# A change to a kernel

A Trainium2 kernel in raw Bass for eight cores. Each change is traced through the code before it is run; then its result is given, and at the end why.

## The inputs

From the reference program:

~~~python
D_MODEL = 1024
BATCH = 1
SEQ = 512
DEPTH = 1
GRID_W = 64
CTX_LEN = 256
N_HEADS = 8
QK_NOPE_DIM = 128
ROPE_DIM = 64
V_HEAD_DIM = 128
QK_HEAD_DIM = QK_NOPE_DIM + ROPE_DIM
Q_LORA_RANK = 256
KV_LORA_RANK = 128
ROPE_BASE = 10000.0
ATTN_SCALE = QK_HEAD_DIM ** -0.5
Q_BLOCK = 128
POOL_WINDOWS = (2, 4, 8, 16)
POOL_GROUPS = 4
POOL_WIDTH = D_MODEL
POOL_GROUP_DIM = POOL_WIDTH // POOL_GROUPS
N_BRANCHES = 2
KV_IN = KV_LORA_RANK + ROPE_DIM
Q_OFF = KV_IN
POOL_OFF = Q_OFF + Q_LORA_RANK
GATE_OFF = POOL_OFF + POOL_WIDTH
IN_WIDTH = GATE_OFF + N_BRANCHES * D_MODEL
PEER_HEADS = 8
N_KEYS = 128
N_EXPERTS = N_KEYS * N_KEYS
PEER_QDIM = 256
PEER_HALF = PEER_QDIM // 2
PEER_TOPK = 16
TOKEN_CHUNK = 128
EPS = 1e-6
kernel_name = "hybrid_mla_pool_peer_dit_block"
_drawn_inputs = setup_inputs
def setup_inputs(seed: int = 0) -> dict:
    key = jax.random.key(seed)
    ks = jax.random.split(key, 22)
    f32 = jnp.float32
    def nrm(k, shape, scale):
        return jax.random.normal(k, shape, f32) * scale
    def gain(k, shape):
        return 1.0 + 0.1 * jax.random.normal(k, shape, f32)
    return {
        "x": nrm(ks[0], (BATCH, SEQ, D_MODEL), 1.0),
        "c": nrm(ks[1], (BATCH, D_MODEL), 1.0),
        "ctx": nrm(ks[2], (BATCH, CTX_LEN, D_MODEL), 1.0),
        "c_ctx": nrm(ks[3], (D_MODEL,), 1.0),
        "w_ada": nrm(ks[4], (DEPTH, D_MODEL, 6 * D_MODEL), 0.5 * D_MODEL ** -0.5),
        "b_ada": nrm(ks[5], (DEPTH, 6 * D_MODEL), 0.01),
        "g_mix_pre": gain(ks[6], (DEPTH, D_MODEL)),
        "g_mix_post": gain(ks[7], (DEPTH, D_MODEL)),
        "g_ffn_pre": gain(ks[8], (DEPTH, D_MODEL)),
        "g_ffn_post": gain(ks[9], (DEPTH, D_MODEL)),
        "w_in": nrm(ks[10], (DEPTH, D_MODEL, IN_WIDTH), D_MODEL ** -0.5),
        "g_q_lora": gain(ks[11], (DEPTH, Q_LORA_RANK)),
        "w_uq": nrm(ks[12], (DEPTH, Q_LORA_RANK, N_HEADS * QK_HEAD_DIM), Q_LORA_RANK ** -0.5),
        "g_kv_lora": gain(ks[13], (DEPTH, KV_LORA_RANK)),
        "w_ukv": nrm(ks[14], (DEPTH, KV_LORA_RANK, N_HEADS * (QK_NOPE_DIM + V_HEAD_DIM)), KV_LORA_RANK ** -0.5),
        "w_pool": nrm(ks[15], (DEPTH, POOL_GROUPS, POOL_GROUP_DIM, POOL_GROUP_DIM), POOL_GROUP_DIM ** -0.5),
        "pool_scale": gain(ks[16], (DEPTH, POOL_WIDTH)),
        "w_out": nrm(ks[17], (DEPTH, D_MODEL, D_MODEL), D_MODEL ** -0.5),
        "peer_wq": nrm(ks[18], (DEPTH, D_MODEL, PEER_HEADS * PEER_QDIM), D_MODEL ** -0.5),
        "peer_keys": nrm(ks[19], (DEPTH, 2, N_KEYS, PEER_HALF), PEER_HALF ** -0.5),
        "peer_u": nrm(ks[20], (DEPTH, N_EXPERTS, D_MODEL), D_MODEL ** -0.5),
        "peer_v": nrm(ks[21], (DEPTH, N_EXPERTS, D_MODEL), D_MODEL ** -0.5),
    }
def setup_inputs(seed=0):
    import zlib
    import numpy as np
    out = dict(_drawn_inputs(seed))
    spreads = {}
    factors = {'g_q_lora': 3.154}
    for name, (base, spread) in spreads.items():
        noise = np.random.default_rng([zlib.crc32(name.encode()), seed]).standard_normal(out[name].shape)
        drawn = base * np.exp(spread * noise) if base else spread * noise
        out[name] = __import__('jax').numpy.asarray(drawn.astype(out[name].dtype))
    for name, factor in factors.items():
        out[name] = (out[name] * factor).astype(out[name].dtype)
    return out
~~~

## The kernel

This version passes the check below. Parts that the changes do not touch are left out, as marked.

~~~python
import concourse.bass as bass
from concourse import mybir
from contextlib import ExitStack
F32 = mybir.dt.float32
U32 = mybir.dt.uint32
ALU = mybir.AluOpType
ACT = mybir.ActivationFunctionType
AX = mybir.AxisListType
CORES = 8
P = 128
D = 1024
KC = D // P
# ... lines 13 to 17 left out
OWN = T // CORES
PAD = 8
SPAN = OWN + 2 * PAD
MINE = slice(PAD, PAD + OWN)
H = 8
# ... lines 23 to 26 left out
SCALE = float(QDIM) ** -0.5
WINDOWS = (2, 4, 8, 16)
PH = 8
HG = PH // 2
NK = 128
TOPK = 16
SLOTS = HG * TOPK
EPS = 1e-6
CHUNK = 2 * D
# ... lines 36 to 50 left out
for _k, _w in TABLES.items():
    TAB_AT[_k] = _n
    _n += _w
NTAB = _n
SAME = {"iota": TOPK, "inv_count": len(WINDOWS) * OWN, "inside": SPAN}
SAME_AT = {}
_n = 0
for _k, _w in SAME.items():
    SAME_AT[_k] = _n
    _n += _w
NSAME = _n
# ... lines 62 to 68 stand in the diff
        name, _, n = item.partition("*")
        for _ in range(int(n or 1)):
            stream.append((name, seen.get(name, 0), "dve" if name == "ada_rows" else "pe"))
            seen[name] = seen.get(name, 0) + 1
    return stream
STREAM = _stream()
AT = {(n, i): at for at, (n, i, _) in enumerate(STREAM)}
# ... lines 76 to 86 stand in the diff
class Steps:
    def __init__(self, eng, sem):
        self.eng, self.sem, self.n = eng, sem, 0
    def add(self, ins):
        ins.then_inc(self.sem, 1)
        self.n = self.n + 1
    def sync(self):
        self.eng.wait_ge(self.sem, self.n)
    def link(self, ins):
        self.add(ins)
        self.sync()
def build(nc, a, out):
    ctx = ExitStack()
    with ctx:
        arena_bytes = nc.sbuf_bytes_remaining // 64 * 64
        ctx.enter_context(nc.sbuf_tensor("arena", [P, arena_bytes // 4], F32))
# ... lines 103 to 115 left out
        sb = Region(0)
# ... lines 117 to 145 left out
        o_rs = sb("o_rs", [P, 1])
# ... lines 147 to 151 left out
        idx = sb("idx", [P, SLOTS], U32)
        dot = sb("dot", [P, SLOTS])
        gel = sb("gel", [P, SLOTS])
        gate = sb("gate", [P, HG, TOPK])
        gsum = sb("gsum", [P, HG])
        grec = sb("grec", [P, HG])
# ... lines 158 to 192 left out
        RING_AT = sb.at
        sb = Region(p_t_start)
# ... lines 195 to 198 left out
        sb = Region(silu_bc_start)
# ... lines 200 to 206 left out
        sb = Region(START)
# ... lines 208 to 211 left out
        sb = Region(kv_start)
# ... lines 213 to 217 left out
        sb = Region(EARLY)
# ... lines 219 to 222 left out
        sb = Region(EARLY)
# ... lines 224 to 228 left out
        q_t = [sb(f"q_t{b}", [P, 2, P]) for b in range(2)]
        s_sb = [sb(f"s_sb{b}", [P, 2, NK]) for b in range(HG)]
        s_work = sb("s_work", [P, 2, NK])
        cand = sb("cand", [P, TOPK, TOPK])
        cand_work = sb("cand_work", [P, TOPK * TOPK])
        cand8 = sb("cand8", [P, 8, 8])
        top = sb("top", [P, 2, TOPK])
        top_i = sb("top_i", [P, 2, TOPK], U32)
        best = sb("best", [P, TOPK])
        pos = sb("pos", [P, TOPK], U32)
        pos_half = sb("pos_half", [P, 2, TOPK], U32)
# ... lines 240 to 252 stand in the diff
        RING = (arena_bytes - RING_AT) // (4 * CHUNK)
        ring = [sb(f"ring{b}", [P, CHUNK]) for b in range(RING)]
        ps = ctx.enter_context(nc.psum_tensor("ps", [P, 8, 512], F32))
        def bank(n, w=512):
            return ps[:, n, 0:w]
        def banks2(n, w):
            return ps[:, n:n + 2, :].rearrange("p a b -> p (a b)")[:, 0:w]
        def tiles(n, w=OWN):
            return ps[:, n, 0:KC * w].rearrange("p (k t) -> p k t", t=w)
        def col(name, n=0):
            return cols[:, COL_AT[name] + n:COL_AT[name] + n + 1]
# ... lines 264 to 269 left out
        def chunk(name, i, parts):
            w = a[name].shape[2]
            return ring[AT[name, i] % RING][:, 0:w].rearrange("p (a b) -> p a b", a=parts)
        def sem(name):
            return ctx.enter_context(nc.semaphore(name))
# ... lines 275 to 279 left out
        ring_in = [sem(f"ring_in{b}") for b in range(RING)]
        rows_in = [sem(f"rows_in{b}") for b in range(RING)]
        pe_used, dve_used, v_used = sem("pe_used"), sem("dve_used"), sem("v_used")
        dve_step, act_step, pool_step = sem("dve_step"), sem("act_step"), sem("pool_step")
# ... lines 284 to 308 left out
            sem, ("gates_ready", "gp_ready", "mrg_tok_ready", "mrg_turned", "mrg_ready"))
        y_tok_ready, y_turned = sem("y_tok_ready"), sem("y_turned")
        y_sq_ready, y_sum_done, y_std_ready, x_mid_ready = map(
            sem, ("y_sq_ready", "y_sum_done", "y_std_ready", "x_mid_ready"))
        xm_part_ready = sem("xm_part_ready")
        xm_sq_ready, xm_sum_done, xm_std_ready = map(sem, ("xm_sq_ready", "xm_sum_done", "xm_std_ready"))
        hf_ready, hf_turned, hf_tok_ready = sem("hf_ready"), sem("hf_turned"), sem("hf_tok_ready")
        q_tok_ready, q_turned = sem("q_tok_ready"), sem("q_turned")
        late_in, silu_gate_ready, gate_rows_done = map(sem, ("late_in", "silu_gate_ready", "gate_rows_done"))
        gate_in = [sem(f"gate_in{n}") for n in range(len(ENDS))]
        gcol_ready, gdiag_ready, final_rows_done, final_rows_ready = map(
# ... lines 320 to 328 stand in the diff
            sem, ("o_sq_ready", "o_sum_done", "o_std_ready", "out_ready", "out_stored"))
        NCH = len(STREAM)
        def wait_free(eng, at):
            before = at - RING
            if before < 0:
                return
            if before >= NCH:
                eng.wait_ge(v_used, before - NCH + 1)
            else:
                eng.wait_ge(pe_used if STREAM[before][2] == "pe" else dve_used, _use_count(before))
        def wait_chunk(eng, name, i):
            at = AT[name, i]
            eng.wait_ge(ring_in[at % RING], 16 * (at // RING + 1))
        def wait_used(eng, name, i):
            eng.wait_ge(pe_used, _use_count(AT[name, i]))
        block = ctx.enter_context(nc.Block())
        @block.sync
        def _(sp):
            for at, (name, i, _) in enumerate(STREAM):
                if at == 1:
                    sp.dma_start(w_kv[:, :, :], a["w_kv"]).then_inc(kv_w_in, 16)
                if at in X_BEFORE:
                    b = X_BEFORE.index(at)
                    sp.dma_start(x_t[:, 2 * b:2 * b + 2, :].rearrange("p k t -> p (k t)"), a["x_t"][b]).then_inc(x_in[b], 16)
# ... lines 353 to 360 stand in the diff
        def _(pool):
            step = Steps(pool, pool_step)
            g = nc.gpsimd
            g.memset(ones[:, :], 1.0).then_inc(ones_ready, 1)
            pool.wait_ge(ones_ready, 1)
            g.affine_select(ident[:, :], ones[:, :], pattern=[[-1, P]], compare_op=ALU.is_equal, fill=0.0, base=0,
                            channel_multiplier=1).then_inc(ident_ready, 1)
            g.memset(silu[:, :, :], 0.0).then_inc(silu_cleared, 1)
            for i in range(4):
                pool.wait_ge(x_in[i], 16)
            step.link(g.tensor_copy(x_own[:, :, :], x_t[:, :, MINE]))
# ... lines 372 to 376 left out
            step.link(g.tensor_tensor(h_in[:, :, :], h_own[:, :, :], inside, ALU.mult))
            step.link(g.tensor_tensor(win[0][:, :, 1:SPAN], h_in[:, :, 0:SPAN - 1], h_in[:, :, 1:SPAN], ALU.add))
            lo, hi, sh, cur = 1, SPAN, 1, 0
            for n in range(len(WINDOWS)):
                step.link(g.tensor_tensor(h_pool[:, n, :, :], win[cur][:, :, MINE],
                                          inv[:, n, :].unsqueeze(1).to_broadcast([P, KC, OWN]), ALU.mult))
                g.tensor_tensor(h_pool[:, n, :, :], h_pool[:, n, :, :], h_in[:, :, MINE],
                                ALU.subtract).then_inc(h_pool_ready, 1)
                if n < len(WINDOWS) - 1:
                    nl, nh = lo + sh, hi - sh
                    step.link(g.tensor_tensor(win[1 - cur][:, :, nl:nh], win[cur][:, :, nl - sh:nh - sh],
                                              win[cur][:, :, nl + sh:nh + sh], ALU.add))
                    lo, hi, sh, cur = nl, nh, 2 * sh, 1 - cur
            pool.wait_ge(gates_ready, 2)
            pool.wait_ge(rows_copied, 2)
            g.tensor_tensor(gates[:, 1, :], gates[:, 1, :], scale_row[:, :], ALU.mult).then_inc(gp_ready, 1)
            for s in range(SLOTS):
                at = NCH + s
                if s == SLOTS // 2:
                    pool.wait_ge(gcol_ready, 2)
                    g.tensor_copy(silu_gate[:, :, :], silu[:, :, 0:1].to_broadcast([P, KC, OWN])).then_inc(silu_gate_ready, 1)
                    g.tensor_tensor(gcol_diag[:, :, :], ident[:, :].unsqueeze(1).to_broadcast([P, KC, P]),
                                    gcol_ffn[:, :].unsqueeze(2).to_broadcast([P, KC, P]), ALU.mult).then_inc(gdiag_ready, 1)
# ... lines 400 to 433 stand in the diff
            f = nc.scalar.activation
            act.dma_start(small[:, :], a["small"]).then_inc(small_in, 16)
            act.dma_start(same_rows[0:2, :], a["rows"]).then_inc(rows_loaded, 16)
            act.wait_ge(ones_ready, 1)
            f(spare[:, 0:1], ones[:, 0:1], ACT.Silu)
            act.wait_ge(small_turned, 1)
            act.wait_ge(silu_cleared, 1)
            f(silu[:, :, 0:2], bank(6, SMALL_N).rearrange("p (k s) -> p k s", s=2), ACT.Silu).then_inc(silu_ready, 1)
            f(cols[:, :], ps[:, 6, SMALL_N:SMALL_N + NCOLS], ACT.Copy).then_inc(cols_ready, 1)
            f(spare[:, 1:2], ones[:, 0:1], ACT.Sqrt)
# ... lines 444 to 477 left out
            for at in (0, QUARTER):
                f(shift_kv[at:at + 1, 0:LAT], ps[at:at + 1, 2, 2 * KV_W:2 * KV_W + LAT], ACT.Copy).then_inc(shift_kv_ready, 1)
                f(shift_kv[at:at + 1, LAT:], ps[at:at + 1, 3, 2 * KV_W:2 * KV_W + ROPE], ACT.Copy).then_inc(shift_kv_ready, 1)
# ... lines 481 to 549 left out
            act.dma_start(late_rows[0:2, :], a["late_rows"]).then_inc(late_in, 16)
            for s in range(SLOTS):
# ... lines 552 to 555 left out
                if s == SLOTS - 8:
                    act.wait_ge(final_rows_done, 1)
                    f(x_mid_tok[:, :], bank(4), ACT.Copy).then_inc(final_rows_ready, 1)
                    f(gcol_row[:, :], bank(5), ACT.Copy).then_inc(final_rows_ready, 1)
            f(spare[:, 2:3], col("eps"), ACT.Sqrt)
            for side, done, n in ((0, acc_left, 1), (1, v_used, SLOTS)):
                act.wait_ge(done, n)
                w = slice(side * D // 4, (side + 1) * D // 4)
                f(y_sq.rearrange("p k t -> p (k t)")[:, w], bank(2 + side, D // 4), ACT.Square,
                  accum_out=o_ss[:, side:side + 1]).then_inc(o_sq_ready, 1)
# ... lines 566 to 568 left out
        def _(dve):
# ... lines 570 to 591 left out
            def mod_rows(i):
                if i == 0:
                    dve.wait_ge(silu_row_ready, 1)
                wait_chunk(dve, "ada_rows", i)
                rows = chunk("ada_rows", i, 2)
                for n in range(2):
                    m = BLOCKS[2 * i + n]
                    ins = v.scalar_tensor_tensor(out=rows[:, n, :], in0=rows[:, n, :], scalar=1.0, in1=silu_row[:, :],
                                                 op0=ALU.mult, op1=ALU.mult, accum_out=modf_raw[:, m:m + 1])
                    if n == 0:
                        step.add(ins)
                    else:
                        ins.then_inc(dve_used, 1)
            dve.wait_ge(cols_ready, 1)
            for k in range(KC):
                dve.wait_ge(mod_done, k + 1)
                both = bada[:, 0:2 * KC].rearrange("p (w k) -> p w k", w=2)[:, :, k:k + 1].to_broadcast([P, 2, 2])
                v.tensor_tensor(modc[:, k, :, :], ps[:, 7, 0:4].rearrange("p (w s) -> p w s", w=2),
                                both, ALU.add).then_inc(mod_copied, 1)
                dve.wait_ge(mod_copied, k + 1)
                v.tensor_scalar(a_mix[:, k, :], modc[:, k, 1, :], 1.0, col("g_mix_pre", k),
                                ALU.add, ALU.mult).then_inc(a_mix_ready, 1)
                dve.wait_ge(a_mix_ready, k + 1)
                dve.wait_ge(kv_w_in, 16)
                for s in range(2):
                    v.tensor_scalar(w_kva[:, k, s, :], w_kv[:, k, :], a_mix[:, k, s:s + 1], None,
                                    ALU.mult).then_inc(w_kva_ready, 1)
# ... lines 619 to 623 left out
                if k == KC - 2:
                    dve.wait_ge(x_std_ready, 1)
                    step.link(v.reciprocal(own_rs[:, :], x_std[:, 0:SPAN]))
                    v.tensor_tensor(h_own[:, :, :], x_t[:, :, 0:SPAN], own_rs[:, :].unsqueeze(1).to_broadcast([P, KC, SPAN]),
                                    ALU.mult).then_inc(xn_ready, 1)
# ... lines 629 to 631 left out
            v.reciprocal(x_rs[:, :], ps[:, 1, C:C + KT]).then_inc(x_rs_ready, 1)
            step.link(v.tensor_scalar(gq_scaled[:, :], colv("g_q"), SCALE, None, ALU.mult))
            mod_rows(3)
            def mod_vector(n):
                dve.wait_ge(dve_used, 4 * n + 4)
                step.sync()
                at = slice(n * KC, (n + 1) * KC)
                step.link(v.tensor_tensor(modf[:, at], modf_raw[:, at], bada[:, (2 + n) * KC:(3 + n) * KC], ALU.add))
# ... lines 640 to 642 left out
            for n in range(KT // 2):
                v.tensor_tensor(kv_sb[:, 2 * n:2 * n + 2, :], bank(2 + n, 2 * KV_W).rearrange("p (a w) -> p a w", w=KV_W),
                                x_rs[:, 2 * n:2 * n + 2].unsqueeze(2).to_broadcast([P, 2, KV_W]),
                                ALU.mult).then_inc(kv_copied, 1)
# ... lines 647 to 652 left out
            for half in range(2):
                step.add(v.tensor_tensor(pairs(rot_a[:, :, :])[:, :, :, half, :],
                                         pairs(kv_sb[:, 0:LT, LAT:])[:, :, :, half, :], cos, ALU.mult))
            for half in range(2):
                step.add(v.tensor_tensor(pairs(rot_b[:, :, :])[:, :, :, half, :],
                                         pairs(kv_sb[:, 0:LT, LAT:])[:, :, :, 1 - half, :],
                                         pairs(sin)[:, :, :, half, :], ALU.mult))
            dve.wait_ge(kv_std_ready, 1)
            step.link(v.reciprocal(kv_rs[:, :], kv_std[:, :]))
            v.tensor_tensor(ckvn[:, :, :], kv_sb[:, :, 0:LAT], kv_rs[:, :].unsqueeze(2).to_broadcast([P, KT, LAT]),
                            ALU.mult).then_inc(ckvn_ready, 1)
            dve.wait_ge(cq_std_ready, 1)
            step.link(v.reciprocal(tok_rs[:, :], tok_std[:, :]))
            for k in range(2):
                v.scalar_tensor_tensor(out=cqn[:, k, :], in0=ps[:, 1, k * OWN:(k + 1) * OWN], scalar=gq_scaled[:, k:k + 1],
                                       in1=tok_rs[:, :], op0=ALU.mult, op1=ALU.mult).then_inc(cqn_ready, 1)
# ... lines 669 to 678 left out
            for half in range(2):
                step.add(v.tensor_tensor(pairs(qr_swap[:, :, :])[:, :, :, half, :], pairs(raw)[:, :, :, 1 - half, :],
                                         pairs(sin)[:, :, :, half, :], ALU.mult))
            for half in range(2):
                step.add(v.tensor_tensor(pairs(qr_tok[:, :, :])[:, :, :, half, :], pairs(raw)[:, :, :, half, :], cos, ALU.mult))
# ... lines 684 to 688 left out
            v.tensor_scalar(q_lat[:, :], bank(0), col("g_kv"), None, ALU.mult).then_inc(q_lat_ready, 1)
# ... lines 690 to 693 left out
            def norm_rows(qt):
                dve.wait_ge(exp_ready, qt + 1)
                step.link(v.reciprocal(rinv[:, qt:qt + 1], rsum[:, qt:qt + 1]))
                v.tensor_scalar(prob[qt][:, :], prob[qt][:, :], rinv[:, qt:qt + 1], None, ALU.mult).then_inc(prob_ready, 1)
# ... lines 698 to 715 left out
            v.tensor_scalar(o_lat[:, :], bank(0), col("g_kv"), None, ALU.mult).then_inc(o_lat_ready, 1)
            gt_m = mod_vector(0)
            step.link(v.tensor_tensor(gcol_mix[:, :], gt_m, colv("g_mix_post"), ALU.mult))
            dve.wait_ge(gates_ready, 2)
            wait_used(dve, "uv", 0)
            step.add(v.tensor_tensor(attn_g[:, :], bank(1), gates[:, 0, :], ALU.mult))
            wait_used(dve, "w_pool", 0)
            dve.wait_ge(gp_ready, 1)
            step.link(v.tensor_tensor(pool_g[:, :], bank(2), gates[:, 1, :], ALU.mult))
# ... lines 725 to 731 left out
            step.link(v.tensor_tensor(y_n[:, :, :], tiles(5), per_feature(gcol_mix[:, :]), ALU.mult))
            dve.wait_ge(y_std_ready, 1)
            step.link(v.reciprocal(tok_rs[:, :], tok_std[:, :]))
            step.link(v.tensor_tensor(y_n[:, :, :], y_n[:, :, :], per_token(tok_rs[:, :]), ALU.mult))
# ... lines 736 to 738 left out
            step.link(v.scalar_tensor_tensor(out=a_ffn[:, :], in0=sc_f, scalar=1.0, in1=colv("g_ffn_pre"),
                                             op0=ALU.add, op1=ALU.mult))
# ... lines 741 to 743 left out
            step.link(v.tensor_tensor(y_n[:, :, :], x_mid[:, :, :], per_feature(a_ffn[:, :]), ALU.mult))
            dve.wait_ge(xm_std_ready, 1)
            step.link(v.reciprocal(tok_rs[:, :], tok_std[:, :]))
            step.link(v.tensor_tensor(y_n[:, :, :], y_n[:, :, :], per_token(tok_rs[:, :]), ALU.mult))
# ... lines 748 to 751 left out
            def expert_ids(hg, first, n=TOPK):
                at = slice(first, first + 8)
# ... lines 754 to 760 left out
                for p in range(2):
                    step.add(v.tensor_tensor(pick[:, p, at, 0:n], pick[:, p, at, 0:n],
                                             top_i[:, p, 0:n].unsqueeze(1).to_broadcast([P, 8, n]), ALU.mult))
                step.sync()
                step.link(v.tensor_reduce(sel[:, :, at], pick[:, :, at, 0:n], AX.X, ALU.add))
                ids = slice(hg * TOPK + first, hg * TOPK + first + 8)
                v.scalar_tensor_tensor(out=idx[:, ids], in0=sel[:, 0, at], scalar=float(NK),
                                       in1=sel[:, 1, at], op0=ALU.mult, op1=ALU.add).then_inc(idx_ready, 1)
            def first_eight():
# ... lines 770 to 780 left out
                step.link(v.max(best[:, 0:8], cf))
                step.link(v.max_index(pos[:, 0:8], best[:, 0:8], cf))
                expert_ids(0, 0, 8)
            def route(hg):
# ... lines 785 to 805 left out
                step.link(v.max(best[:, 0:8], cf))
# ... lines 807 to 812 left out
                step.link(v.max(best[:, 8:16], cand_work[:, :]))
# ... lines 814 to 818 left out
            def gate_norm(hg):
                dve.wait_ge(gate_exp, hg + 1)
                step.link(v.reciprocal(grec[:, hg:hg + 1], gsum[:, hg:hg + 1]))
                step.link(v.tensor_scalar(gate[:, hg, :], gate[:, hg, :], grec[:, hg:hg + 1], None, ALU.mult))
            def expert_dot(s):
                dve.wait_ge(rows_in[s % RING], 16 * (s // RING + 1))
                u = ring[(NCH + s) % RING][:, 0:D]
                v.scalar_tensor_tensor(out=u, in0=u, scalar=1.0, in1=hf_tok[:, :], op0=ALU.mult, op1=ALU.mult,
                                       accum_out=dot[:, s:s + 1]).then_inc(dot_ready, 1)
            def expert_weight(s):
                dve.wait_ge(gelu_ready, s + 1)
                if s >= 4:
                    dve.wait_ge(v_used, s - 3)
                v.tensor_scalar(diag[s % 4][:, :], fold[:, 0:OWN], gel[:, s:s + 1], gate[:, s // TOPK, s % TOPK:s % TOPK + 1],
                                ALU.mult, ALU.mult).then_inc(diag_ready, 1)
            for s in range(SLOTS):
                if s in ROUTE_BEFORE:
                    hg = ROUTE_BEFORE.index(s)
                    if hg == 0:
# ... lines 838 to 851 stand in the diff
                                        ALU.mult).then_inc(gcol_ready, 1)
# ... lines 853 to 875 stand in the diff
                w = slice(side * D // 4, (side + 1) * D // 4)
                step.add(v.tensor_tensor(gcol_row[:, w], bank(2 + side, D // 4), gcol_row[:, w], ALU.mult))
            dve.wait_ge(o_std_ready, 1)
            step.link(v.reciprocal(o_rs[:, :], o_std[:, :]))
# ... lines 880 to 890 stand in the diff
            def products(dst, weights, moving, n=KC):
                for k in range(n):
                    ins = mm(dst, weights(k), moving(k), start=(k == 0), stop=(k == n - 1))
                return ins
            def token_sums(dst, sq):
                return products(dst, lambda k: ones[:, :], lambda k: sq[:, k, :])
            def square_totals():
                pe.wait_ge(sq_added, KC)
                mm(bank(0), ones[:, :], sq_all[:, 0:T], start=True, stop=True)
                mm(bank(1, C), ones[:, :], sq_all[:, T:KEYS], start=True, stop=True).then_inc(x_sum_done, 1)
            def turn_x_std():
                pe.wait_ge(x_std_ready, 1)
                for t in range(KT):
                    ins = mm(ps[:, 1, C + t:C + t + 1], x_std[0:1, t * P:(t + 1) * P], ones[0:1, 0:1], start=True, stop=True)
                ins.then_inc(x_std_turned, 1)
            def mix_mod(k):
# ... lines 907 to 910 left out
                for j in range(KC):
                    q = slice((j % 4) * QUARTER, (j % 4 + 1) * QUARTER)
                    ins = mm(ps[q, 5 + k % 2, 0:2 * P], silu[:, j, :], w[:, j, :], start=(j < 4), stop=(j >= 4),
                             tile_position=(0, q.start))
                ins.then_inc(pe_used, 1)
            def mix_mod_turn(k):
# ... lines 917 to 919 left out
                for n in range(2):
                    ins = mm(ps[:, 7, 2 * n:2 * n + 2], mod_row[k % 2][:, n * P:(n + 1) * P], colv("quarter"),
                             start=True, stop=True)
                ins.then_inc(mod_done, 1)
            def kv_product(k):
                pe.wait_ge(w_kva_ready, 2 * k + 2)
                for t in range(KT):
                    mm(ps[:, 2 + t // 2, (t % 2) * KV_W:(t % 2 + 1) * KV_W], x_t[:, k, t * P:(t + 1) * P],
                       w_kva[:, k, int(t >= LT), :], start=(k == 0 and t % 2 == 0), stop=False, skip_group_check=True)
                for s, at in enumerate((0, QUARTER)):
                    for bank_n, w in ((2, slice(0, LAT)), (3, slice(LAT, KV_W))):
                        ins = mm(ps[at:at + 1, bank_n, 2 * KV_W:2 * KV_W + w.stop - w.start], modc[:, k, 0, s:s + 1],
                                 w_kv[:, k, w], start=False, stop=False, skip_group_check=True, tile_position=(0, at))
                return ins
            def kv_shift():
                pe.wait_ge(shift_kv_ready, 4)
                for t in range(KT):
                    at = 0 if t < LT else QUARTER
                    ins = mm(ps[:, 2 + t // 2, (t % 2) * KV_W:(t % 2 + 1) * KV_W], x_std[at:at + 1, t * P:(t + 1) * P],
                             shift_kv[at:at + 1, :], start=False, stop=True, skip_group_check=True, tile_position=(at, 0))
# ... lines 940 to 942 left out
            for n in range(SMALL_W):
                ins = nc.tensor.transpose(ps[:, 6, n * SMALL_N:(n + 1) * SMALL_N], small[:, n * P:(n + 1) * P],
# ... lines 945 to 948 left out
            mm(bank(7, NSAME), ones[0:1, :], same_rows[0:1, P + D // 2:], start=True, stop=True)
            mm(bank(4), same_rows[0:2, 0:P], same_rows[0:2, P:P + D // 2], start=True, stop=True).then_inc(rows_spread, 1)
            pe.wait_ge(silu_spread, 1)
            for k in range(KC):
                ins = mm(ps[:, 2 + k // 4, (k % 4) * P:(k % 4 + 1) * P], silu_bc[:, k, :], ident[:, :], start=True, stop=True)
# ... lines 954 to 971 left out
            def project(name, i, bank_n, at, tokens):
                wait_chunk(pe, name, i)
                w = chunk(name, i, KC)
                for k in range(KC):
                    for half in range(2):
                        ins = mm(ps[half * OWN:(half + 1) * OWN, bank_n, at:at + P], tokens(k), w[:, k, half * P:(half + 1) * P],
                                 start=(k == 0), stop=(k == KC - 1), tile_position=(0, half * OWN))
                ins.then_inc(pe_used, 1)
            def keep_warm(n):
                for _ in range(n):
                    mm(bank(0, P), ones[:, :], ident[:, :], start=True, stop=True)
# ... lines 983 to 1016 left out
            for b, ws in ((0, slice(0, H // 2 * P)), (1, slice(H // 2 * P, w_half))):
                for k in range(2):
                    for half in range(2):
                        ins = mm(ps[half * OWN:(half + 1) * OWN, b, 0:ws.stop - ws.start], cqn[:, k, :],
                                 chunk("uq", k, 1)[:, 0, half * w_half + ws.start:half * w_half + ws.stop],
                                 start=(k == 0), stop=(k == 1), tile_position=(0, half * OWN))
# ... lines 1023 to 1032 left out
            for m in range(H):
                hs = slice(m * OWN, (m + 1) * OWN)
                ins = mm(ps[:, 0, hs], chunk("uk", 0, H)[:, m // 2 + m % 2 * (H // 2), :], qn[:, hs], start=True, stop=True)
            ins.then_inc(pe_used, 1)
            def scores(first):
# ... lines 1038 to 1040 left out
                def parts(qt):
                    return [(bank(2 * (qt % 2) + b, ks.stop - ks.start), ks) for b, ks in ((0, slice(0, T)), (1, slice(T, KEYS)))]
                for qt in both:
                    for dst, ks in parts(qt):
                        mm(dst, q_lat[:, qt * P:(qt + 1) * P], ckv_t[:, ks], start=True, stop=False)
                for b in range(2):
                    for qt in both:
                        dst, ks = parts(qt)[b]
                        rot = slice(qt % 2 * ROPE, (qt % 2 + 1) * ROPE)
                        ins = mm(dst, qr[rot, qt // 2, :], kr_t[rot, ks], start=False, stop=True, tile_position=(rot.start, 0))
# ... lines 1051 to 1084 left out
            for h in range(H):
                half, m = h % 2, 2 * (h % (H // 2)) + h // (H // 2)
                ins = mm(ps[half * OWN:(half + 1) * OWN, 1, (h // 2) * P:(h // 2 + 1) * P], o_lat[:, m * OWN:(m + 1) * OWN],
                         chunk("uv", 0, H)[:, h, :], start=True, stop=True, tile_position=(0, half * OWN))
# ... lines 1089 to 1092 left out
            for g in range(len(WINDOWS)):
                for k in range(2):
                    for half in range(2):
                        ins = mm(ps[half * OWN:(half + 1) * OWN, 2, g * P:(g + 1) * P], pooled[:, 2 * g + k, :],
                                 w[:, 2 * g + k, half * P:(half + 1) * P], start=(k == 0), stop=(k == 1),
                                 tile_position=(0, half * OWN))
# ... lines 1099 to 1110 left out
            mm(bank(7, OWN), ones[:, :], xm_part[:, :], start=True, stop=True).then_inc(xm_sum_done, 1)
# ... lines 1112 to 1114 left out
            for hg in range(HG):
# ... lines 1116 to 1124 left out
                if hg >= 2:
                    pe.wait_ge(sc_copied, hg - 1)
                for p in range(2):
                    ins = mm(ps[:, 6 + hg % 2, p * NK:(p + 1) * NK], q_t[hg % 2][:, p, :], keys[:, p, :],
                             start=True, stop=True)
                ins.then_inc(sc_done, 1)
                if hg == 0:
                    pe.wait_ge(hf_ready, 2)
                    for k in range(KC):
                        ins = nc.tensor.transpose(banks2(0, D)[:, k * P:(k + 1) * P],
                                                  hfd[:, k, :, :].rearrange("p a t -> p (a t)"), ident[:, :])
# ... lines 1136 to 1147 stand in the diff
                                 start=(s == 0), stop=(s == SLOTS - 1), tile_position=(0, half * OWN))
                    if s == SLOTS - 1 and side == 0:
                        ins.then_inc(acc_left, 1)
                ins.then_inc(v_used, 1)
                for _ in range(WARM.get(s, 0)):
                    mm(bank(7, P), ones[:, :], ident[:, :], start=True, stop=True)
                if s == SLOTS - 10:
                    pe.wait_ge(gdiag_ready, 1)
                    for k in range(KC):
                        half, at = k // 4, (k % 4) * P
                        mm(ps[half * OWN:(half + 1) * OWN, 4, at:at + P], x_mid[:, k, :], ident[:, :], start=True, stop=True,
                           tile_position=(0, half * OWN))
                        ins = mm(ps[half * OWN:(half + 1) * OWN, 5, at:at + P], ones[:, 0:OWN], gcol_diag[:, k, :],
# ... lines 1161 to 1181 stand in the diff
    span = [t % T for t in range(lo, hi)]
    rest = [t for t in range(T) if t not in set(span)]
    inside = np.array([0 <= t < T for t in range(lo, hi)], np.float32)
    return np.array(span + rest), inside
def _tables(core):
    import numpy as np
    f = np.float32
    order, inside = _order(core)
    grid_w, n_freq = 64, ROPE // 4
    inv_freq = (f(10000.0) ** (-np.arange(n_freq, dtype=f) / f(n_freq))).astype(f)
    place = np.stack([order // grid_w, order % grid_w], axis=1).astype(f)
    ang = place[:, :, None] * inv_freq
    cos, sin = np.cos(ang).astype(f).reshape(T, ROPE // 2), np.sin(ang).astype(f)
    sin = np.stack([-sin, sin], axis=2).reshape(T, ROPE)
    mine = core * OWN + np.arange(OWN)
    inv = np.stack([1.0 / (np.minimum(mine + w // 2, T) - np.maximum(mine - w // 2, 0)) for w in WINDOWS]).astype(f)
    tabs = {
        "rot_cos": cos.reshape(LT, P, ROPE // 2).transpose(1, 0, 2).reshape(P, -1),
        "rot_sin": sin.reshape(LT, P, ROPE).transpose(1, 0, 2).reshape(P, -1),
        "rot_q": np.tile(np.concatenate([cos[MINE], sin[MINE]], axis=1), (2, 1)),
    }
    alike = {"iota": np.arange(TOPK), "inv_count": inv.reshape(-1), "inside": inside}
    return (np.ascontiguousarray(np.concatenate([tabs[n] for n in TABLES], axis=1).astype(f)),
            np.concatenate([alike[n] for n in SAME]).astype(f))
def _layout(x, c, ctx, c_ctx, w_ada, b_ada, g_mix_pre, g_mix_post, g_ffn_pre, g_ffn_post, w_in, g_q_lora, w_uq,
            g_kv_lora, w_ukv, w_pool, pool_scale, w_out, peer_wq, peer_keys, peer_u, peer_v):
    import numpy as np
    def chunks(w):
        n = w.shape[1] // 256
        return w.reshape(KC, P, n, 256).transpose(2, 1, 0, 3).reshape(n, P, KC * 256)
    def vec(t):
        return t.reshape(-1, P).T
    win = w_in[0]
    q_off, pool_off, gate_off = KV_W, KV_W + 256, KV_W + 256 + D
    uq = w_uq[0].reshape(2, P, 2, H // 2, QDIM)
    uq = np.concatenate([uq[..., :P].reshape(2, P, 2, -1), uq[..., P:].reshape(2, P, 2, -1)], axis=-1)
    ukv = w_ukv[0].reshape(LAT, H, 2 * P)
    cols = np.concatenate([vec(b_ada[0]), vec(g_mix_pre[0]), vec(g_mix_post[0]), vec(g_ffn_pre[0]), vec(g_ffn_post[0]),
                           vec(g_q_lora[0]), vec(g_kv_lora[0]),
                           np.full((P, 1), EPS, np.float32),
                           (np.arange(P)[:, None] % QUARTER == np.arange(2)[None, :]).astype(np.float32)], axis=1)
    cond = np.stack([vec(c[0]), vec(c_ctx)], axis=-1).reshape(P, 2 * KC)
    small = np.concatenate([cond, cols, np.zeros((P, SMALL_W * SMALL_N - 2 * KC - NCOLS), np.float32)], axis=1)
    shared = {
        "small": small.reshape(P, SMALL_W, SMALL_N).transpose(2, 1, 0).reshape(SMALL_N, SMALL_W * P),
        "keys": peer_keys[0].transpose(2, 0, 1),
        "w_kv": win[:, 0:KV_W].reshape(KC, P, KV_W).transpose(1, 0, 2),
# ... lines 1229 to 1235 stand in the diff
        "uq": uq.reshape(2, P, H * QDIM),
        "uk": ukv[:, :, 0:P].transpose(2, 1, 0).reshape(1, P, H * LAT),
        "uv": ukv[:, :, P:].reshape(1, P, H * P),
        "w_pool": w_pool[0].reshape(4, 2, P, 2 * P).transpose(2, 0, 1, 3).reshape(1, P, CHUNK),
        "w_out": chunks(w_out[0]),
        "wq": chunks(peer_wq[0].reshape(D, 2, HG, 2, P).transpose(0, 2, 3, 1, 4).reshape(D, -1)),
        "experts": np.concatenate([peer_u[0], peer_v[0].reshape(-1, 2, 2, D // 4).transpose(0, 2, 1, 3).reshape(-1, D)], axis=1),
    }
    shared = {k: np.ascontiguousarray(w) for k, w in shared.items()}
    halves = np.repeat(np.eye(2, dtype=np.float32), OWN, axis=1)
    shared["late_rows"] = np.ascontiguousarray(np.concatenate([halves, b_ada[0][5 * D:].reshape(2, D // 2)[:, FRONT:]], axis=1))
    scale = pool_scale[0].reshape(4, 2, P).transpose(1, 0, 2).reshape(2, D // 2)
    own = []
    for core in range(CORES):
        order, _ = _order(core)
        tokens = np.concatenate([x[0][order], ctx[0]], axis=0)
        tab, alike = _tables(core)
        own.append({"x_t": np.ascontiguousarray(tokens.reshape(KEYS, 4, 2, P).transpose(1, 3, 2, 0).reshape(4, P, 2 * KEYS)),
                    "tab": tab,
                    "rows": np.concatenate([halves, scale, np.stack([alike, np.zeros_like(alike)])], axis=1)})
    return shared, own
def kernel(**inputs):
# ... lines 1258 to 1270 left out
    parts = [r.results[i]["out_0"].reshape(2, OWN, D // 2).transpose(1, 0, 2).reshape(OWN, D) for i in range(CORES)]
    return _np.concatenate(parts, axis=0).reshape(1, T, D)
~~~

## The check

Each version is built for the chip and then run in the instruction-level simulator with its race detector on. The run must end, and the outputs must be finite and agree with the reference within bounds. A version can fail by a data race, a semaphore race, a deadlock, NaN or inf, wrong values, a read of memory that it has not written, or a refusal by the build. The simulator fills memory that was never written with NaN and refuses most reads of bytes that still belong to an earlier tile.

## Change 1, to the kernel above

~~~diff
--- before.py
+++ after.py
@@ -62,7 +62,7 @@
 NROWS = P + D // 2 + NSAME
 _ORDER = ("ada_mix*6 ada_rows ada_mix*2 ada_rows*2 w_lora ada_rows w_gate*2 uq*2 w_gate uk w_gate ada_rows w_gate*2 ada_rows "
           "w_gate*2 ada_rows w_poolx*4 uv w_pool ada_rows w_out*2 ada_rows w_out*2 ada_rows*3 wq*8 "
-          "ada_rows*3")
+          "ada_rows*2")
 def _stream():
     seen, stream = {}, []
     for item in _ORDER.split():
@@ -76,11 +76,10 @@
 X_BEFORE = [1, 2, 4, 5]
 ROUTE_BEFORE = [0, 4, 16, 32]
 AT_ONCE = SLOTS - 6
-LAST = 2
-LATE = [3, 7]
+LATE = [2, 3, 6, 7]
 BLOCKS = [m for m in range(4 * KC) if m - 3 * KC not in LATE]
-FRONT = D // 2 - P
-ENDS = ((0, 4), (4, 6), (6, 8))
+FRONT = D // 4
+ENDS = ((0, 0, 8), (1, 0, 4), (1, 4, 6), (1, 6, 8))
 WARM = {s: 4 for s in range(SLOTS - 9, SLOTS - 4)} | {SLOTS - 4: 3, SLOTS - 3: 3}
 def _use_count(at):
     return sum(1 for _, _, e in STREAM[:at + 1] if e == STREAM[at][2])
@@ -240,13 +239,11 @@
         pick = sb("pick", [P, 2, TOPK, TOPK])
         sel = sb("sel", [P, 2, TOPK])
         x_mid_tok = y_tok
-        idx_last = [[sb(f"idx_last{s}_{n}", [P, 1], U32) for n in range(2)] for s in range(LAST)]
-        idx_side = [sb(f"idx_side{n}", [P, 1], U32) for n in range(2)]
         gcol_row = sb("gcol_row", [P, D // 2])
         assert sb.at <= LATE_END
         sb = Region(START)
         gcol_diag = sb("gcol_diag", [P, KC, P])
-        late_rows = sb("late_rows", [P, 2 * P])
+        late_rows = sb("late_rows", [P, 3 * P])
         silu_gate = sb("silu_gate", [P, KC, OWN])
         assert sb.at <= START_END
         sb = Region(RING_AT)
@@ -320,9 +317,6 @@
             sem, ("gcol_ready", "gdiag_ready", "final_rows_done", "final_rows_ready"))
         q_t_ready, sc_done, sc_copied = sem("q_t_ready"), sem("sc_done"), sem("sc_copied")
         logits_ready, gate_exp, idx_ready = sem("logits_ready"), sem("gate_exp"), sem("idx_ready")
-        idx_last_ready, idx_side_ready = sem("idx_last_ready"), sem("idx_side_ready")
-        v_last_in = [sem(f"v_last_in{n}") for n in range(LAST - 1)]
-        v_side_in = [sem(f"v_side_in{n}") for n in range(2)]
         dot_ready, gelu_ready, diag_ready = sem("dot_ready"), sem("gelu_ready"), sem("diag_ready")
         acc_left = sem("acc_left")
         o_sq_ready, o_sum_done, o_std_ready, out_ready, out_stored = map(
@@ -353,8 +347,8 @@
                 wait_free(sp, at)
                 w = a[name].shape[2]
                 sp.dma_start(ring[at % RING][:, 0:w], a[name][i]).then_inc(ring_in[at % RING], 16)
-            for n, w in ((0, slice(0, FRONT)), (1, slice(FRONT, D // 2))):
-                sp.wait_ge(out_ready, n + 1)
+            for n, w in ((2, slice(0, FRONT + P)), (3, slice(FRONT + P, D // 2))):
+                sp.wait_ge(out_ready, n)
                 sp.dma_start(out[:, w], x_mid_tok[:, w]).then_inc(out_stored, 16)
             sp.wait_ge(out_stored, 32)
         @block.gpsimd
@@ -400,34 +394,14 @@
                 if s % 8 == 0:
                     pool.wait_ge(idx_ready, s // 8 + 1)
                 wait_free(pool, at)
-                if s >= SLOTS - LAST:
-                    continue
                 g.indirect_dma_start(out=ring[at % RING][:, :], out_offset=None, in_=a["experts"],
                                      in_offset=bass.IndirectOffsetOnAxis(ap=idx[:, s:s + 1], axis=0),
                                      ).then_inc(rows_in[s % RING], 16)
-            halves = a["experts"].rearrange("e (t d) -> (e t) d", t=2)
-            pool.wait_ge(idx_last_ready, 2 * LAST)
-            for l in range(LAST):
-                s = SLOTS - LAST + l
-                g.indirect_dma_start(out=ring[(NCH + s) % RING][:, 0:D], out_offset=None, in_=halves,
-                                     in_offset=bass.IndirectOffsetOnAxis(ap=idx_last[l][0][:, :], axis=0),
-                                     ).then_inc(rows_in[s % RING], 16)
-            for l in range(LAST - 1):
-                s = SLOTS - LAST + l
-                g.indirect_dma_start(out=ring[(NCH + s) % RING][:, D:2 * D], out_offset=None, in_=halves,
-                                     in_offset=bass.IndirectOffsetOnAxis(ap=idx_last[l][1][:, :], axis=0),
-                                     ).then_inc(v_last_in[l], 16)
-            quarters = a["experts"].rearrange("e (t d) -> (e t) d", t=4)
-            pool.wait_ge(idx_side_ready, 2)
-            for side in range(2):
-                at = D + side * D // 2
-                g.indirect_dma_start(out=ring[(NCH + SLOTS - 1) % RING][:, at:at + D // 2], out_offset=None, in_=quarters,
-                                     in_offset=bass.IndirectOffsetOnAxis(ap=idx_side[side][:, :], axis=0),
-                                     ).then_inc(v_side_in[side], 16)
-            wait_free(pool, NCH + SLOTS)
-            for n, (lo, hi) in enumerate(ENDS):
+            for n, (b, lo, hi) in enumerate(ENDS):
                 w = slice(lo * 2 * P, hi * 2 * P)
-                g.dma_start(ring[(NCH + SLOTS) % RING][:, w], a["gate_end"][:, w]).then_inc(gate_in[n], 16)
+                if lo == 0:
+                    wait_free(pool, NCH + SLOTS + b)
+                g.dma_start(ring[(NCH + SLOTS + b) % RING][:, w], a["gate_end"][b][:, w]).then_inc(gate_in[n], 16)
         @block.scalar
         def _(act):
             step = Steps(act, act_step)
@@ -838,14 +812,14 @@
                         first_eight()
                     route(hg)
                     if hg == 0:
-                        for i in range(12, 15):
+                        for i in range(12, 14):
                             mod_rows(i)
-                        dve.wait_ge(dve_used, 15)
+                        dve.wait_ge(dve_used, 14)
                         step.sync()
                         def front(t):
-                            return t.rearrange("p (h k) -> p h k", h=2)[:, :, 0:3]
+                            return t.rearrange("p (h k) -> p h k", h=2)[:, :, 0:2]
                         def late(t):
-                            return t.rearrange("p (h k) -> p h k", h=2)[:, :, 3:4]
+                            return t.rearrange("p (h k) -> p h k", h=2)[:, :, 2:4]
                         at = slice(3 * KC, 4 * KC)
                         step.link(v.tensor_tensor(front(modf[:, at]), front(modf_raw[:, at]), front(bada[:, 5 * KC:6 * KC]), ALU.add))
                         v.tensor_tensor(front(gcol_ffn[:, :]), front(modf[:, at]), front(colv("g_ffn_post")),
@@ -853,23 +827,11 @@
                         v.tensor_copy(late(gcol_ffn[:, :]), late(colv("g_ffn_post"))).then_inc(gcol_ready, 1)
                         dve.wait_ge(hf_tok_ready, 1)
                     gate_norm(hg)
-                    if hg == HG - 1:
-                        dve.wait_ge(idx_ready, 2 * HG)
-                        for l in range(LAST):
-                            of = SLOTS - LAST + l
-                            for n in range(2):
-                                v.tensor_scalar(idx_last[l][n][:, :], idx[:, of:of + 1], 2.0, float(n), ALU.mult,
-                                                ALU.add).then_inc(idx_last_ready, 1)
-                        for side in range(2):
-                            v.tensor_scalar(idx_side[side][:, :], idx[:, SLOTS - 1:SLOTS], 4.0, 2.0 + side, ALU.mult,
-                                            ALU.add).then_inc(idx_side_ready, 1)
                 expert_dot(s)
                 if 0 < s <= AT_ONCE:
                     expert_weight(s - 1)
-                if AT_ONCE <= s < SLOTS - LAST:
+                if s >= AT_ONCE:
                     expert_weight(s)
-            for s in range(SLOTS - LAST, SLOTS):
-                expert_weight(s)
             dve.wait_ge(final_rows_ready, 2)
             for side in range(2):
                 dve.wait_ge(o_sq_ready, side + 1)
@@ -880,11 +842,12 @@
             w = slice(0, FRONT)
             v.scalar_tensor_tensor(out=x_mid_tok[:, w], in0=gcol_row[:, w], scalar=o_rs[:, :], in1=x_mid_tok[:, w],
                                    op0=ALU.mult, op1=ALU.add).then_inc(out_ready, 1)
-            w = slice(FRONT, D // 2)
-            dve.wait_ge(gate_rows_done, 1)
-            step.link(v.scalar_tensor_tensor(out=gcol_row[:, w], in0=bank(0, P), scalar=o_rs[:, :], in1=gcol_row[:, w],
-                                             op0=ALU.mult, op1=ALU.mult))
-            v.tensor_tensor(x_mid_tok[:, w], gcol_row[:, w], x_mid_tok[:, w], ALU.add).then_inc(out_ready, 1)
+            for b, done in ((0, 1), (1, len(ENDS))):
+                w = slice(FRONT + b * P, FRONT + (b + 1) * P)
+                dve.wait_ge(gate_rows_done, done)
+                step.link(v.scalar_tensor_tensor(out=gcol_row[:, w], in0=bank(b, P), scalar=o_rs[:, :],
+                                                 in1=gcol_row[:, w], op0=ALU.mult, op1=ALU.mult))
+                v.tensor_tensor(x_mid_tok[:, w], gcol_row[:, w], x_mid_tok[:, w], ALU.add).then_inc(out_ready, 1)
         @block.tensor
         def _(pe):
             mm = nc.tensor.matmul
@@ -1136,12 +1099,8 @@
                     ins.then_inc(hf_turned, 1)
             for s in range(SLOTS):
                 pe.wait_ge(diag_ready, s + 1)
-                if SLOTS - LAST <= s < SLOTS - 1:
-                    pe.wait_ge(v_last_in[s - SLOTS + LAST], 16)
                 rows = ring[(NCH + s) % RING][:, D:2 * D]
                 for side in range(2):
-                    if s == SLOTS - 1:
-                        pe.wait_ge(v_side_in[side], 16)
                     for half in range(2):
                         at = side * D // 2 + half * D // 4
                         ins = mm(ps[half * OWN:(half + 1) * OWN, 2 + side, 0:D // 4], diag[s % 4][:, :], rows[:, at:at + D // 4],
@@ -1161,21 +1120,23 @@
                                  start=True, stop=True, tile_position=(0, half * OWN))
                     ins.then_inc(final_rows_done, 1)
                     pe.wait_ge(late_in, 16)
-                    mm(bank(0, P), late_rows[0:2, 0:P], late_rows[0:2, P:2 * P], start=True, stop=False, skip_group_check=True)
+                    for b in range(2):
+                        mm(bank(b, P), late_rows[0:2, 0:P], late_rows[0:2, (b + 1) * P:(b + 2) * P], start=True, stop=False,
+                           skip_group_check=True)
             pe.wait_ge(fold_ready, 2)
             pe.wait_ge(o_sq_ready, 1)
             mm(bank(6, 1), fold[:, :], o_ss[:, 0:1], start=True, stop=False)
             pe.wait_ge(o_sq_ready, 2)
             mm(bank(6, 1), fold[:, :], o_ss[:, 1:2], start=False, stop=True).then_inc(o_sum_done, 1)
             pe.wait_ge(silu_gate_ready, 1)
-            w = ring[(NCH + SLOTS) % RING].rearrange("p (k h f) -> p k h f", k=KC, h=2)
-            for n, (lo, hi) in enumerate(ENDS):
+            for n, (b, lo, hi) in enumerate(ENDS):
+                w = ring[(NCH + SLOTS + b) % RING].rearrange("p (k h f) -> p k h f", k=KC, h=2)
                 pe.wait_ge(gate_in[n], 16)
                 for k in range(lo, hi):
                     for half in range(2):
-                        ins = mm(ps[half * OWN:(half + 1) * OWN, 0, 0:P], silu_gate[:, k, :], w[:, k, half, :], start=False,
+                        ins = mm(ps[half * OWN:(half + 1) * OWN, b, 0:P], silu_gate[:, k, :], w[:, k, half, :], start=False,
                                  stop=(k == KC - 1), skip_group_check=True, tile_position=(0, half * OWN))
-            ins.then_inc(gate_rows_done, 1)
+                ins.then_inc(gate_rows_done, 1)
 def _order(core):
     import numpy as np
     lo, hi = core * OWN - PAD, (core + 1) * OWN + PAD
@@ -1229,7 +1190,7 @@
         "ada_mix": w_ada[0][:, 0:2 * D].reshape(KC, P, 2, KC, P).transpose(3, 1, 0, 2, 4).reshape(KC, P, CHUNK),
         "ada_rows": (w_ada[0][:, 2 * D:].T.reshape(4 * KC, P, D)[BLOCKS].reshape(-1, 2, P, D).transpose(0, 2, 1, 3)
                      .reshape(-1, P, CHUNK)),
-        "gate_end": (w_ada[0][:, 5 * D:].reshape(KC, P, 2, D // 2)[..., FRONT:].transpose(1, 0, 2, 3).reshape(P, CHUNK)),
+        "gate_end": (w_ada[0][:, 5 * D:].reshape(KC, P, 2, 4, P)[..., 2:4, :].transpose(3, 1, 0, 2, 4).reshape(2, P, CHUNK)),
         "w_lora": chunks(win[:, q_off:pool_off]),
         "w_poolx": chunks(win[:, pool_off:gate_off]),
         "w_gate": chunks(win[:, gate_off:]),
~~~

### Trace

1. Hunks in order.
 - `_ORDER`: trailing `ada_rows*3` becomes `*2`.
 - Constants: `LAST` goes, `LATE=[2,3,6,7]`, `FRONT=256`, `ENDS` gets four (b, lo, hi) entries.
 - SBUF: `idx_last`, `idx_side` removed; `late_rows` is 3*P wide, moving `silu_gate`.
 - Semaphores `idx_last_ready`, `idx_side_ready`, `v_last_in`, `v_side_in` removed.
 - SP: two stores, waiting `out_ready` 2 and 3.
 - Pool: all 64 gathers are full rows; `gate_end` takes two ring slots.
 - DVE: `mod_rows` 12..13, front/late split 2+2, index arithmetic removed, weights in the main loop, two late blocks from banks 0 and 1.
 - PE: waits removed, bias into banks 0 and 1, gate products per entry, `gate_rows_done` per entry.
 - Host: `gate_end` becomes (2, P, CHUNK).

2. Stream count. `ada_rows` items sum 1+2+1+1+1+1+1+1+3+2 = 14. `BLOCKS` has 32-4 = 28 entries, two per chunk, so 14 chunks. Indices 24..27 of `BLOCKS` are 24, 25, 28, 29, which are blocks 0, 1, 4, 5 of the last vector. Chunks 0..11 still hold blocks 0..23, so `mod_vector(2)` with its wait of 12 is unchanged.

3. Are unwritten `modf_raw` columns read? Blocks 26, 27, 30, 31 are never written. `front` views [P,2,4] and takes `0:2`, giving exactly 0, 1, 4, 5. `late` takes `2:4`, filled from `g_ffn_post`. Both instructions increment `gcol_ready`, totalling 2, the Pool's wait. `dve_used` reaches 14 once `mod_rows(13)` finishes, and `step.sync()` covers the n==0 halves. No unwritten column is reached.

4. SBUF. START region's printed tail is 4096 + 1536 + 2048 = 7680 bytes against 7168 before, growth of 512. `START_END` stands in unprinted lines, so the assertion cannot be summed. The other region shrinks by six small tensors. The earlier holders of the extra bytes are also unprinted; the ACT load of `late_rows` comes just before its expert loop and `silu_gate` is written at Pool s=32, both far after the opening phase.

5. Pool gathers. For s=0, 8, 63 the waits on `idx_ready` are 1, 2, 8. The index for s=62 and 63 is covered by the eighth increment; the removed waits served only removed buffers. `wait_free` for s=63 waits `v_used >= 64-RING`. Each full gather adds 16 to `rows_in[s % RING]`, and `expert_dot(s)` waits `16*(s//RING+1)`. An earlier gather in that slot has fully landed before the slot is freed, so no count is shared by two in-flight DMAs.

6. Does PE read the V half of s=62 or 63 before it lands? `v_last_in` and `v_side_in` waits are gone. PE waits `diag_ready >= s+1`. `expert_weight(s)` follows `expert_dot(s)`, which waited for the whole row's 16. One DMA now carries both halves, so the chain rows_in, dot, weight, diag covers D:2D.

7. Weight loop. s=1 issues weight 0; s=57 issues 56; s=58 issues 57 then 58; s=59 issues 59; s=63 issues 63. Each weight appears once, in order. Weight 58 waits `gelu_ready >= 59`, which needs dot 58, already issued. It waits `v_used >= 55`, so PE must finish s=54.
 - PE at s=54 has `diag_ready` 55 from DVE trip 55. After its products it waits `gdiag_ready` (Pool s=32) and `late_in` (issued before ACT's loop).
 - ACT at s=56 waits `final_rows_done` 1, given by PE in that same branch.
 No cycle appears. ACT's gelu lines are left out.

8. Gate slots. `wait_free(pool, NCH+64)` waits `v_used >= 65-RING`; for b=1 it waits `66-RING`. The slots are consecutive and distinct for a ring deeper than one. Their previous users are experts 64-RING and 65-RING. `v_used` implies PE's read is done, and through diag, gelu and `dot_ready` that DVE's in-place write finished. Entries (1,4,6) and (1,6,8) reuse slot b=1 in disjoint columns, 1024:1536 and 1536:2048, so one wait suffices. Each entry has its own `gate_in[n]`, four semaphores.

9. Is bank 1 free for the bias at s=54? Its last printed writer is the transpose into `banks2(0, D)` at hg==0. The `hf_tok` reader is unprinted, but DVE waits `hf_tok_ready` before any dot, and PE reaches s=54 only through `diag_ready` 55. The warm matmuls in the expert loop use bank 7, accumulators 2 and 3, rows 4 and 5, and the sum bank 6. Bank 1 is not touched otherwise by the printed tail.

10. PSUM bits. `start=True` on `bank(b, P)` covers all 128 partitions and columns 0:128. The Trainium skill's PSUM page says a first matmul clears its bank over the written quadrants, then sets the bits of its columns. The bias groups lie in separate banks, so neither clears the other; every later product has `start=False` and adds. Both 64-partition halves lie in the bias coverage.

11. Completion counts. `ins.then_inc(gate_rows_done, 1)` now stands inside the entry loop: n=0 gives 1 after bank 0's eight k, and n=3 gives 4. DVE waits 1 for b=0 and `len(ENDS)`=4 for b=1. Could DVE reading bank 0 collide with PE? PE then writes only bank 1, and touches bank 0 no more. Bank 1 is read only after the fourth increment. Matmuls complete in order, so the last product's increment covers its predecessors.

12. Layout. Host reshape (KC,P,2,4,P)[..., 2:4, :] transposed (3,1,0,2,4) yields [b, p, k, h, f], matching `"p (k h f)"`. Feature = h*512 + (2+b)*128 + f. DVE uses columns 256+b*128 on the half's partitions, the same feature. The host's `late_rows` is 128+256 = 384 wide, and slice (b+1)P:(b+2)P holds the bias for that block. `gcol_row` late columns carry `g_ffn_post` times the summed experts; the product with gate and `o_rs` is correct.

13. Final DVE. The new instruction has one PSUM tensor, one SBUF tensor and an SBUF [P,1] scalar, legal. The link precedes the dependent add. `out_ready` goes 1 (0:256), 2 (256:384), 3 (384:512). SP stores 0:384 after 2 and 384:512 after 3, covering 512 columns; the b=1 write is disjoint from the first store's reads. `out_stored` reaches 32, its wait.

14. Weighing. No printed line yields a fault. The riskiest new access is PE's unguarded read of the last V rows, closed by `dve.wait_ge(rows_in[s % RING], ...)` ahead of `diag_ready`; next is bank 1, closed by `gate_rows_done` 4. The residue is the 512-byte growth against an unprinted limit and the unprinted earlier holders. The forecast is a pass.

Verdict before the run: it passes the check (chance of passing: 87 in 100).

### Result

The version passed the check.

## Why change 1 passed

A near version failed with a data race:

~~~text
PsumBankConflict: PSUM bank conflict (core 0): DVE READ(ps) and the earlier PE WRITE(ps) both use PSUM bank 0, partitions 0-31, and nothing orders them: the earlier instruction is PE instruction #1093 and engine DVE is only synchronized with PE instructions through #1082.
Prior Instruction I-3053 :  PE Matmult out=[dt.float32@ps_set+128:[[4096, 64], [1, 128]]] in=[dt.float32@ring7_176_set+1280:[[2048, 128], [1, 128]], dt.float32@silu_gate_168_set+320:[[512, 128], [1, 64]]] start_tensor_calc=False stop_tensor_calc=False tile_size=(128, 64) tile_position=(0, 0) 
[cut]
~~~

From that version to this one:

~~~diff
--- before.py
+++ after.py
@@ -846,5 +846,5 @@
                 w = slice(FRONT + b * P, FRONT + (b + 1) * P)
                 dve.wait_ge(gate_rows_done, done)
-                step.link(v.scalar_tensor_tensor(out=gcol_row[:, w], in0=ps[:, 0, b * P:(b + 1) * P], scalar=o_rs[:, :],
+                step.link(v.scalar_tensor_tensor(out=gcol_row[:, w], in0=bank(b, P), scalar=o_rs[:, :],
                                                  in1=gcol_row[:, w], op0=ALU.mult, op1=ALU.mult))
                 v.tensor_tensor(x_mid_tok[:, w], gcol_row[:, w], x_mid_tok[:, w], ALU.add).then_inc(out_ready, 1)
@@ -1121,5 +1121,7 @@
                     ins.then_inc(final_rows_done, 1)
                     pe.wait_ge(late_in, 16)
-                    mm(bank(0, 2 * P), late_rows[0:2, 0:P], late_rows[0:2, P:3 * P], start=True, stop=False, skip_group_check=True)
+                    for b in range(2):
+                        mm(bank(b, P), late_rows[0:2, 0:P], late_rows[0:2, (b + 1) * P:(b + 2) * P], start=True, stop=False,
+                           skip_group_check=True)
             pe.wait_ge(fold_ready, 2)
             pe.wait_ge(o_sq_ready, 1)
@@ -1133,5 +1135,5 @@
                 for k in range(lo, hi):
                     for half in range(2):
-                        ins = mm(ps[half * OWN:(half + 1) * OWN, 0, b * P:(b + 1) * P], silu_gate[:, k, :], w[:, k, half, :], start=False,
+                        ins = mm(ps[half * OWN:(half + 1) * OWN, b, 0:P], silu_gate[:, k, :], w[:, k, half, :], start=False,
                                  stop=(k == KC - 1), skip_group_check=True, tile_position=(0, half * OWN))
                 ins.then_inc(gate_rows_done, 1)
~~~

The fragile place is the tail, where the gate products now finish in two stages. PE does `ins.then_inc(gate_rows_done, 1)` after each of the four `ENDS` entries. DVE reads the first late block after count 1, while PE may still be working on the three entries with b=1.

What keeps this right is the bank choice: PE writes `ps[half * OWN:(half + 1) * OWN, b, 0:P]` and DVE reads `bank(b, P)`. After count 1, PE leaves bank 0 alone, and bank 1 is read only after `len(ENDS)`, which is 4.

The near version put both blocks in bank 0, at `b * P:(b + 1) * P`. Its columns were disjoint and its counts the same, yet the run failed: "DVE READ(ps) and the earlier PE WRITE(ps) both use PSUM bank 0, partitions 0-31". The named write is at `ps_set+128` with `silu_gate` offset 320, that is k=5 of entry (1, 4, 6), so the read is likely the one released by count 1.

The deciding rule, given by the message and by the Trainium skill's PSUM page, is that two engines must be ordered per bank and quadrant, even where their columns differ. The split bias is sound too: each `start=True` matmul covers 128 partitions and 128 columns of its own bank, so every later `start=False` product adds to it.

On a chip. No chip run of this version is shown, and a pass in the simulator leaves that open.

The trace in hindsight. The forecast was right. Step 11 decided it: it asked whether DVE's read of bank 0 could meet PE, and answered that "PE then writes only bank 1". Step 10 supplied the separate bias groups.

Step 5 is false where it says "For s=0, 8, 63 the waits on `idx_ready` are 1, 2, 8": s=63 issues no such wait, because 63 % 8 is 7; the wait for 8 stands at s=56. The index is covered all the same. The other counts hold on recount: 14 chunks, 28 blocks, 7680 against 7168 bytes, and `v_used` 55 before weight 58.

Step 4 left `START_END` and the earlier holders open, and step 7 the gelu lines; the pass settles these for build and simulator only.

To carry over. When a change lets one engine read part of a PSUM result while TensorE is still producing the rest, check that the two parts lie in different banks, or at least different quadrants; disjoint columns of one bank do not suffice.
